# A change to a kernel

A Trainium2 kernel in raw Bass. Each change is traced through the code before it is run; then its result is given, and at the end why.

## The inputs

From the reference program:

~~~python
D_MODEL = 1024
BATCH = 1
SEQ = 256
DEPTH = 2
GRID_W = 64
MEM_LEN = 256
HEAD_DIM = 64
Q_BLOCK = 128
ROPE_THETA = 10000.0
LN_EPS = 1e-5
RMS_EPS = 1e-6
NA_HEADS = 4
NA_ROWS = 8
NA_COLS = 16
GQA_HEADS = 8
GQA_KV_HEADS = 2
GQA_GROUP = GQA_HEADS // GQA_KV_HEADS
MLA_HEADS = 4
MLA_Q_RANK = 256
MLA_KV_RANK = 128
MLA_NOPE = 64
MLA_ROPE = 32
MLA_V = 64
N_BRANCH = 3
A_WIDTH = NA_HEADS * HEAD_DIM
B_WIDTH = GQA_HEADS * HEAD_DIM
C_WIDTH = MLA_HEADS * MLA_V
IN_SPLITS = (A_WIDTH, A_WIDTH, A_WIDTH,
             B_WIDTH, GQA_KV_HEADS * HEAD_DIM, GQA_KV_HEADS * HEAD_DIM,
             MLA_Q_RANK, MLA_KV_RANK, MLA_ROPE,
             N_BRANCH * D_MODEL)
IN_COLS = sum(IN_SPLITS)
MEM_HEADS = 4
MEM_HEAD_DIM = D_MODEL // MEM_HEADS
D_FF = ((8 * D_MODEL // 3 + 127) // 128) * 128
N_EXPERTS = 8
TOP_K = 2
N_DENSE = (DEPTH + 1) // 2
N_MOE = DEPTH // 2
ALPHA = (2 * DEPTH) ** 0.25
BETA = (8 * DEPTH) ** -0.25
ATT_HEADS = D_MODEL // HEAD_DIM
MAX_REACH = 2048
def setup_inputs(seed=0):
    out = dict(first_inputs(seed))
    for name, value in second_inputs(seed + 1).items():
        if name != "x":
            out[name + "_2"] = value
    return out
def setup_inputs(seed=0):
    import zlib
    import numpy as np
    out = dict(_drawn_inputs(seed))
    spreads = {}
    factors = {'na_rpb': 2.83,
     'gqa_q_norm': 8.0,
     'gqa_k_norm': 8.0,
     'mla_q_norm': 4.377,
     'mla_kv_norm': 3.814,
     'ssm_a_re_2': 200.0,
     'ssm_glu_b_2': 8.0,
     'ssm_a_im_2': 30.76,
     'ssm_log_dt_2': 34.648,
     'ssm_b_re_2': 42.792,
     'ssm_b_im_2': 42.856,
     'ssm_c_re_2': 43.44,
     'ssm_c_im_2': 42.568}
    for name, (base, spread) in spreads.items():
        noise = np.random.default_rng([zlib.crc32(name.encode()), seed]).standard_normal(out[name].shape)
        drawn = base * np.exp(spread * noise) if base else spread * noise
        out[name] = jnp.asarray(drawn.astype(out[name].dtype))
    for name, factor in factors.items():
        out[name] = (out[name] * factor).astype(out[name].dtype)
    return out
~~~

## The kernel

This version passes the check below. Parts that the changes do not touch are left out, as marked.

~~~python
from contextlib import ExitStack, contextmanager
import numpy as np
import concourse.bass as bass
from concourse import mybir
ALU = mybir.AluOpType
ACT = mybir.ActivationFunctionType
F32 = mybir.dt.float32
U32 = mybir.dt.uint32
AX = mybir.AxisListType
P = 128
T = 256
NT = T // P
D = 1024
KD = D // P
DEPTH = 2
GRID_W = 64
# ... lines 17 to 20 left out
NA_HEADS, NA_COLS = 4, 16
# ... lines 22 to 25 left out
D_FF = ((8 * D // 3 + 127) // 128) * 128
KF = D_FF // P
N_EXPERTS = 8
# ... lines 29 to 41 left out
EVEN_IN, EVEN_OUT = 5120, 1536
POOL_W = 2048
POOL_WINDOWS = (2, 4, 8, 16)
NEG = -1.0e30
TWO_PI_HI = 6.28125
TWO_PI_LO = 2 * np.pi - TWO_PI_HI
# ... lines 48 to 57 stand in the diff
C_END = 1896
TILE_AT = [(m // 2) % 4 + 4 * (2 * (m // 8) + m % 2) for m in range(SSM_TILES)]
def weight_tiles(k_tiles, widths, group):
    off, out = 0, []
    for c, w in enumerate(widths):
# ... lines 63 to 69 left out
class Line:
    def __init__(self, eng, sems):
        self.eng, self.sems = eng, sems
        self.seen, self.reg, self.per = {}, None, {}
# ... lines 74 to 77 left out
    def at(self, name, count):
        return self.sems(name), self.value(name, count)
    def next(self, name, k=1):
        self.seen[name] = self.seen.get(name, 0) + k
        return self.at(name, self.seen[name])
    def passed(self, name, k=1):
        self.seen[name] = self.seen.get(name, 0) + k
    @contextmanager
    def loop(self, n, per):
        before = dict(self.seen)
        self.per = per
        with self.eng.Fori(0, n) as reg:
            self.reg = reg
            yield reg
            self.reg = None
        for k, v in self.seen.items():
            d = v - before.get(k, 0)
            if d:
                assert per.get(k, 0) == d, (k, d, per.get(k))
                self.seen[k] += (n - 1) * d
# ... lines 98 to 100 left out
        self.next, self.uses = 0, [0] * n
        self.order = list(range(n))
    def emptied(self, b):
        return f"{self.name}{b}_emptied"
def program(nc, d, out, stop=None):
    ctx = ExitStack()
    with ctx:
# ... lines 108 to 110 left out
        def sems(name):
            if name not in sem_table:
                sem_table[name] = ctx.enter_context(nc.semaphore(name))
            return sem_table[name]
        weights = sb("weights", [P, NSLOT, SLOT])
        h = sb("h", [P, NT, D])
        hT = sb("hT", [P, KD, T])
        big_flat = sb("big", [P, NT * EVEN_IN])
        att = sb("att", [P, 6144])
        prob = sb("prob", [P, 2, NT, T])
        probT = sb("probT", [P, 2, NT, T])
        bias = sb("bias", [P, 2, NT, T])
        norm_par = sb("norm_par", [P, 2, 2, D])
        head_gain = sb("head_gain", [P, 1024])
# ... lines 125 to 137 left out
        gate = sb("gate", [P, NT, N_EXPERTS + 1])
        tmp8 = sb("tmp8", [P, NT, N_EXPERTS])
        chosen = sb("chosen", [P, NT, N_EXPERTS])
        place = sb("place", [P, NT, N_EXPERTS + 1])
        most = sb("most", [P, 1])
        bias_values = sb("bias_values", [P, 2])
        most_i = sb("most_i", [P, 1], mybir.dt.int32)
        ssm_par = sb("ssm_par", [P, 3, SSM_TILES])
        ssm_s = sb("ssm_s", [P, 16, SSM_TILES])
        headT = att[:, 0:4096]
        yT = att[:, 4096:6144].rearrange("p (k t) -> p k t", t=T)
        big = big_flat[:, 0:NT * ZIN].rearrange("p (t n) -> p t n", t=NT)
        wide = big_flat[:, :].rearrange("p (t n) -> p t n", t=NT)
        ident = const[:, C_ID:C_ID + P]
# ... lines 152 to 164 stand in the diff
        ssm_c = att[:, 3072:4096].rearrange("p (c j n) -> p c j n", c=2, j=SSM_TILES)
        ssm_vec = att[:, 4096:5120].rearrange("p (c n) -> p c n", c=2)
        sinT = big_flat[:, 0:1024].rearrange("p (b i t) -> p b i t", b=2, i=2)
        cosT = big_flat[:, 1024:2048].rearrange("p (b i t) -> p b i t", b=2, i=2)
        rot_in = big_flat[:, 2048:3072].rearrange("p (c i t) -> p c i t", c=2, i=2)
# ... lines 170 to 193 left out
        pair_mem = [ctx.enter_context(nc.psum_tensor(f"pair{i}", [P, NT, 512], F32)) for i in range(2)]
        bank_mem = [ctx.enter_context(nc.psum_tensor(f"bank{i}", [P, 512], F32)) for i in range(4)]
        pairs = Banks("pair", 2, pair_mem)
        banks = Banks("bank", 4, bank_mem)
        jobs, tiles_used = {}, [0]
# ... lines 199 to 202 left out
        def on(stage):
            return STAGES.index(stage) < n_stages
        PER_EXPERT = {"banks_filled": HID_CHUNKS * 2 + 2, "pair0_emptied": 7, "pair1_emptied": 6,
                      "bank0_emptied": 3, "bank1_emptied": 3, "bank2_emptied": 3, "bank3_emptied": 2,
                      "silu_done": HID_CHUNKS}
# ... lines 208 to 216 stand in the diff
            filled = [0]
            slot_owed = [None]
            filling = [None]
            def mm(o, lhsT, rhs, **flags):
                ins = pe.matmul(o, lhsT, rhs, **flags)
                if slot_owed[0] is not None:
                    ins.then_inc(sems(slot_owed[0]), 1)
                    slot_owed[0] = None
                return ins
            def mm_t(o, src, identity):
                return mm(o, src, identity, is_transpose=True, start=True, stop=True)
            def begin(ring, name, late=False, b=None):
                if b is None:
                    b = ring.order[ring.next % len(ring.order)]
                    ring.next += 1
                if ring.uses[b]:
                    pe.wait_ge(*L.at(ring.emptied(b), ring.uses[b]))
                ring.uses[b] += 1
                if not late:
                    filled[0] += 1
                jobs[name] = (ring, b, filled[0], ring.uses[b])
                return ring.views[b]
            def end_late(ins, name):
                ring, b, _, use = jobs[name]
                filled[0] += 1
                jobs[name] = (ring, b, filled[0], use)
                end(ins)
            def end(ins):
                ins.then_inc(sems("banks_filled"), 1)
            def emptied(name):
                ring, b, _, use = jobs[name]
                return L.at(ring.emptied(b), use)
# ... lines 249 to 256 left out
            def next_tile():
                n = tiles_used[0]
                tiles_used[0] += 1
                s = n % NSLOT
                pe.wait_ge(*L.at(f"slot{s}_landed", 16 * (n // NSLOT + 1)))
                return s
            def product(name, lhsT, k_tiles, widths, group):
                tiles = weight_tiles(k_tiles, widths, group)
                outs = []
                for c, k0, nk, w, _ in tiles:
                    s = next_tile()
                    n_out = -(-w // 512)
                    if k0 == 0:
                        outs = [begin(pairs, (name, c * n_out + i)) for i in range(n_out)]
# ... lines 271 to 281 left out
                    else:
                        ins.then_inc(sems(f"slot{s}_used"), 1)
# ... lines 284 to 320 left out
            def heads(name, specs, filler=iter(()), steps=2, before=lambda i: None, behind=lambda i: None):
                n = len(specs)
                for i in range(n + 2):
                    filling[0] = (name, min(i, n - 1))
                    before(i)
                    if i < n:
                        qk, v, width, natural = specs[i]
# ... lines 328 to 427 left out
            def cross(l):
# ... lines 429 to 440 left out
                pe.wait_ge(*emptied((("hT", "mem", l), KD - 2)))
# ... lines 442 to 456 left out
            def ffn_body(name):
                for c in range(HID_CHUNKS + 1):
# ... lines 459 to 467 left out
                    if c:
                        pe.wait_ge(*emptied((name, "up", c - 1)))
# ... lines 470 to 475 left out
                pe.wait_ge(*emptied((name, "hidT", HID_CHUNKS - 1)))
                pe.wait_ge(*emptied((name, "hidT", HID_CHUNKS - 2)))
                outs = [begin(pairs, (name, "down", i)) for i in range(2)]
                k0 = 0
                for g, nk in enumerate(DOWN_GROUPS):
                    s = next_tile()
                    for i in range(2):
                        for t in range(NT):
                            for k in range(nk):
                                at = k * 1024 + 512 * i
                                ins = mm(outs[i][:, t, :], hidT[:, k0 + k, t * P:(t + 1) * P],
                                                weights[:, s, at:at + 512],
                                                start=(k0 + k == 0), stop=(k0 + k == KF - 1))
                        if g == len(DOWN_GROUPS) - 1 and i == 0:
                            end(ins)
                    ins.then_inc(sems(f"slot{s}_used"), 1)
# ... lines 492 to 555 stand in the diff
                with L.loop(n, per):
                    body()
                assert filled[0] - before[0] == per["banks_filled"]
                more = n - 1
                filled[0] += more * (filled[0] - before[0])
                for ring, b in ((pairs, before[1]), (banks, before[2])):
                    for i in range(ring.n):
                        step = ring.uses[i] - b[i]
                        assert per[ring.emptied(i)] == step, (ring.name, i, step)
                        ring.uses[i] += more * step
                tiles_used[0] += more * (tiles_used[0] - before[3])
                pairs.next = banks.next = 0
            def counts():
                c = {"banks_filled": filled[0]}
                for ring in (pairs, banks):
                    c.update({ring.emptied(i): ring.uses[i] for i in range(ring.n)})
                return c
            def moe():
# ... lines 574 to 576 left out
                mm(o[:, 0:8], upper, chosen[:, 0, :], start=True, stop=True)
                mm(o[:, 8:16], ones, chosen[:, 0, :], start=True, stop=False)
                mm(o[:, 8:16], upper, chosen[:, 1, :], start=False, stop=True)
                mm(o[:, 16:24], ones, chosen[:, 0, :], start=True, stop=False)
                end(mm(o[:, 16:24], ones, chosen[:, 1, :], start=False, stop=True))
# ... lines 582 to 603 stand in the diff
                if l == 1:
                    pe.wait_ge(*L.next("router_landed", 16))
                pe.wait_ge(*emptied((("hT", "ffn", l), KD - 2)))
                if l == 0:
                    ffn_body(("ffn", 0))
# ... lines 609 to 616 left out
            def even():
# ... lines 618 to 630 left out
                def before(i):
# ... lines 632 to 653 left out
                outs, names = [], []
# ... lines 655 to 764 left out
            def filled(name):
                return L.at("banks_filled", jobs[name][2])
            def bank(name):
                ring, b, _, _ = jobs[name]
                return ring.views[b], sems(ring.emptied(b))
            def emptied(name):
                ring, b, _, use = jobs[name]
                return L.at(ring.emptied(b), use)
# ... lines 773 to 776 left out
        def _(ve):
# ... lines 778 to 783 left out
            def copy(name, dst, src=lambda o: o[:, :, :]):
                ve.wait_ge(*filled(name))
                o, free = bank(name)
                ve.tensor_copy(dst, src(o)).then_inc(free, 1)
# ... lines 788 to 918 left out
            def mixer(l):
# ... lines 920 to 986 left out
                for b, branch in enumerate(("pa", "pb", "pc")):
                    for c in range(2):
# ... lines 989 to 991 left out
                        o, free = bank(((branch, l), c))
# ... lines 993 to 995 left out
                        else:
                            ve.tensor_tensor(g, g, o[:, :, :], ALU.mult).then_inc(free, 1)
# ... lines 998 to 1024 left out
            def route():
                ve.wait_ge(*filled(("router", 1)))
                o, free = bank(("router", 1))
                ve.tensor_copy(logit[:, :, :], o[:, 0:NT * 8].rearrange("p (t n) -> p t n", t=NT)).then_inc(free, 1)
# ... lines 1029 to 1058 left out
                ve.wait_ge(*filled(("places",)))
                o, free = bank(("places",))
                ve.tensor_tensor(place[:, :, 0:8], o[:, 0:16].rearrange("p (t n) -> p t n", t=NT), chosen[:, :, :],
                                 ALU.mult)
                ve.tensor_reduce(most[:, :], o[:, 16:24], AX.X, ALU.max).then_inc(free, 1)
                ve.wait_ge(*emptied(("places",)))
# ... lines 1065 to 1102 stand in the diff
                link(ve.tensor_scalar(h[:, :, :], h[:, :, :], ALPHA, None, ALU.mult))
# ... lines 1104 to 1117 stand in the diff
                    with L.loop(N_EXPERTS, PER_EXPERT) as ex:
                        ffn_body(("ffn", 1), bass.ds(ex, 1))
# ... lines 1120 to 1130 stand in the diff
                for c in range(HID_CHUNKS + 1):
                    if c < HID_CHUNKS:
                        ve.wait_ge(*L.next("silu_done"))
                        ve.wait_ge(*filled((name, "up", c)))
                        o, free = bank((name, "up", c))
                        ve.tensor_tensor(hid[:, c % 2, :, :], silu[:, c % 2, :, :], o[:, :, 256:512], ALU.mult)\
                          .then_inc(free, 1)
# ... lines 1138 to 1140 left out
                for i in range(2):
                    ve.wait_ge(*filled((name, "down", i)))
                    o, free = bank((name, "down", i))
                    for t in range(NT):
                        hc = h[:, t, 512 * i:512 * i + 512]
                        ins = ve.scalar_tensor_tensor(hc, o[:, t, :], gate[:, t, col], hc, ALU.mult, ALU.add)
                    ins.then_inc(free, 1)
            def ffn(l):
                copies(("hT", "ffn", l), hT, KD)
                if l == 0:
# ... lines 1151 to 1153 left out
                    for i in range(2):
                        ve.wait_ge(*emptied((("ffn", 0), "down", i)))
# ... lines 1156 to 1160 left out
            def even():
# ... lines 1162 to 1176 left out
                def store(name, m):
                    ve.wait_ge(*filled(name))
                    o, free = bank(name)
# ... lines 1180 to 1182 left out
                    ins.then_inc(free, 1)
# ... lines 1184 to 1202 left out
                o, free = bank((("glu",), 0))
# ... lines 1204 to 1323 left out
            def odd():
# ... lines 1325 to 1332 left out
                for gi in range(4):
                    ta = att[:, 4096 + 1024 * (gi % 2):5120 + 1024 * (gi % 2)].rearrange("p (t n) -> p t n", t=NT)
                    ve.wait_ge(*filled((("pw", gi), 0)))
                    o, free = bank((("pw", gi), 0))
# ... lines 1337 to 1366 left out
        def _(act):
            L = Line(act, sems)
            filled, bank, emptied = consumer(L)
            def transposed(name, m):
                act.wait_ge(*filled((name, "probT", m)))
                o, free = bank((name, "probT", m))
# ... lines 1373 to 1381 left out
            def streamed(where):
                for product in ended_in.get(where, ()):
                    act.wait_ge(*filled(product))
                    o, free = bank(product)
                    act.activation(beside(product), o[:, :, :], ACT.Copy).then_inc(free, 1)
            def exps(name, n, scale, masked):
                for i in range(n + 1):
# ... lines 1389 to 1392 left out
                    ring, b, _, _ = jobs[(name, "score", i)]
                    for t in range(NT):
                        p = prob[:, i % 2, t, :]
                        src = p if masked else ring.views[b][:, t * T:(t + 1) * T]
                        ins = act.activation(p, src, ACT.Exp, bias=smax[:, i % 2, t:t + 1],
                                             scale=1.0 if masked else scale, accum_out=ssum[:, i % 2, t:t + 1])
                    ins.then_inc(sems("exp_done") if masked else sems(ring.emptied(b)), 1)
# ... lines 1400 to 1402 left out
            def copies(name, dst, k_tiles):
                for j in k_tiles:
                    act.wait_ge(*filled((name, j)))
                    o, free = bank((name, j))
                    at = j - k_tiles[0]
                    act.activation(dst[:, at:at + 2, :], o[:, :].rearrange("p (k t) -> p k t", t=T), ACT.Copy)\
                       .then_inc(free, 1)
# ... lines 1410 to 1412 left out
            def gates(name, chunks, func, dst):
                for c in chunks:
                    act.wait_ge(*filled((name, c)))
                    o, free = bank((name, c))
                    act.activation(dst(c), o[:, :, :], func).then_inc(free, 1)
            def ffn_body(name):
                for c in range(HID_CHUNKS):
                    act.wait_ge(*filled((name, "up", c)))
                    o, _ = bank((name, "up", c))
                    act.activation(silu[:, c % 2, :, :], o[:, :, 0:256], ACT.Silu).then_inc(sems("silu_done"), 1)
            root()
            for l in range(DEPTH):
# ... lines 1425 to 1441 left out
                if on(f"ffn{l}"):
                    if l == 0:
                        ffn_body(("ffn", l))
                    else:
                        act.wait_ge(*L.next("top_gap"))
# ... lines 1447 to 1459 stand in the diff
                    root()
            if on("even"):
                root()
                dt, re, im, rho, tau, k, sn, cs = [ssm_s[:, i, :] for i in range(8)]
# ... lines 1464 to 1484 left out
                for b in range(SSM_TILES // 2):
# ... lines 1486 to 1493 left out
                    act.activation(S, C, ACT.Identity, bias=bias_values[:, 0:1]).then_inc(sems("turns_ready"), 1)
# ... lines 1495 to 1515 left out
        def _(gp):
            L = Line(gp, sems)
            filled, bank, emptied = consumer(L)
# ... lines 1519 to 1521 left out
            def norm_params():
# ... lines 1523 to 1526 left out
                gp.dma_start(norm_par[:, n % 2, :, :].rearrange("p a n -> p (a n)"),
                             d["norms"][n:n + 1, :].to_broadcast([P, 2 * D])).then_inc(sems(f"norm_par{n % 2}_landed"), 16)
# ... lines 1529 to 1534 left out
            for l in range(DEPTH):
                if on(f"mix{l}"):
# ... lines 1537 to 1540 left out
                    for i in range(NA_HEADS):
# ... lines 1542 to 1545 left out
                        gp.dma_start(bias[:, i % 2, :, :], d["bias"][l, i].rearrange("p (t k) -> p t k", t=NT))\
                          .then_inc(sems(f"bias{i % 2}_landed"), 16)
# ... lines 1548 to 1555 left out
            if on("even"):
                gp.wait_ge(*L.at("normed", 7))
                gp.dma_start(att[:, 2048:4096], d["ssm_w"]).then_inc(sems("ssm_w_landed"), 16)
# ... lines 1559 to 1564 left out
                for b in range(SSM_TILES // 2):
# ... lines 1566 to 1572 left out
                    gp.tensor_tensor(ssm_state[:, 1, :, :], ta, tb, ALU.add).then_inc(sems("im_ready"), 1)
                    gp.wait_ge(*L.next("im_ready"))
            if on("odd"):
                gp.wait_ge(*L.at("normed", 9))
                gp.dma_start(att[:, 4096:6144], d["window"]).then_inc(sems("window_landed"), 16)
# ... lines 1578 to 1581 left out
        def _(sp):
            L = Line(sp, sems)
            n = [0]
            def load(src, width):
                i = n[0]
                n[0] += 1
                s = i % NSLOT
                if i >= NSLOT:
                    sp.wait_ge(*L.at(f"slot{s}_used", i // NSLOT))
                sp.dma_start(weights[:, s, 0:width], src).then_inc(sems(f"slot{s}_landed"), 16)
            def stream(src, k_tiles, widths, group):
                for c, k0, nk, w, off in weight_tiles(k_tiles, widths, group):
                    load(src[:, off:off + nk * w], nk * w)
            def expert(up, down):
                for c in range(HID_CHUNKS):
                    load(up[:, c * 4096:(c + 1) * 4096], 4096)
                k0 = 0
# ... lines 1599 to 1604 stand in the diff
            sp.dma_start(const[:, :], d["const"]).then_inc(sems("const_landed"), 16)
            sp.wait_ge(*L.next("first_norm_landed", 16))
            for l in range(DEPTH):
                if on(f"mix{l}"):
                    stream(d["w_in"][l], KD, Z_WIDTHS, KD)
# ... lines 1610 to 1618 left out
                    stream(d["mem_wq"][l], KD, [512] * 2, KD)
                    stream(kv[:, 3 * KD * 512:], KD, [512], KD)
                    stream(d["mem_wo"][l], KD, [512] * 2, KD)
                if on(f"ffn{l}"):
# ... lines 1623 to 1633 stand in the diff
                stream(d["glu"], 4, [512], 4)
                stream(d["even_out_ssm"], 4, [512] * 2, 4)
            if on("odd"):
                stream(d["odd_in"], KD, [512] * 8, KD)
# ... lines 1638 to 1642 left out
            sp.wait_ge(*L.at("normed", n_norms))
            sp.dma_start(out.rearrange("a (t p) n -> p (a t) n", p=P), h[:, :, :]).then_inc(sems("out_stored"), 16)
            sp.wait_ge(sems("out_stored"), 16)
# ... lines 1646 to 1648 left out
    out, at = np.empty((P, k // P * n), w.dtype), 0
    starts = [sum(widths[:c]) for c in range(len(widths))]
    for c, k0, nk, width, off in weight_tiles(k // P, widths, group):
# ... lines 1652 to 1658 left out
def _window_index():
    rows = T // GRID_W
    r, c = np.arange(T) // GRID_W, np.arange(T) % GRID_W
    first = np.clip(c - NA_COLS // 2, 0, GRID_W - NA_COLS)
# ... lines 1663 to 1669 left out
def _constants():
# ... lines 1671 to 1673 left out
    row, col = (t // GRID_W).astype(np.float32), (t % GRID_W).astype(np.float32)
# ... lines 1675 to 1678 left out
    for at, rot in ((C_COSB, HD), (C_COSC, ROPE_C)):
# ... lines 1680 to 1688 left out
    count = sum(((delta >= 0) & (delta <= w) & (delta % dil == 0)).astype(np.float32)
# ... lines 1690 to 1705 left out
def _layout(i):
# ... lines 1707 to 1749 left out
    for c, (bm, cm) in enumerate(((a["ssm_b_re_2"][0], a["ssm_c_re_2"][0]), (a["ssm_b_im_2"][0], a["ssm_c_im_2"][0]))):
        vb = w[:, 0].reshape(P, 2, 4, P)
        vc = w[:, 1].reshape(P, 2, SSM_TILES, 32)
        for g in range(32):
            j, half = g // 2, g % 2
# ... lines 1755 to 1771 left out
~~~

## The check

Each version is built for the chip and then run in the instruction-level simulator with its race detector on. The run must end, and the outputs must be finite and agree with the reference within bounds. A version can fail by a data race, a semaphore race, a deadlock, NaN or inf, wrong values, a read of memory that it has not written, or a refusal by the build. The simulator fills memory that was never written with NaN and refuses most reads of bytes that still belong to an earlier tile. The race detector takes semaphore waits and drains, with what follows from them, as order. Queue order serves between TensorE's matmuls and transposes, except in the row-tile case below; on another engine it does not order a compute instruction's write after an earlier compute instruction's read, whatever the distance. It also counts as data races, when nothing orders them, two engines on one PSUM bank and 32-partition quadrant, reads included; two matmuls from different row tiles of one tiling mode into one bank and quadrant; and two Pool instructions in which different Q7 cores both read or both write the same 16 partitions, the cores being counted from each operand's start partition. A wait on an engine's compute instruction covers its earlier compute instructions. Most reads of SBUF or PSUM bytes last written under another tensor's name are refused, padding included.

## Change 1, to the kernel above

~~~diff
--- before.py
+++ after.py
@@ -48,10 +48,18 @@
 TURN = 6.2831845
 ROUND = 1.5 * 2.0 ** 23
 TWO_PI = 2 * np.pi
-SLOT = 5120
-NSLOT = 4
+SLOT = 4096
+NSLOT = 5
 HID_CHUNKS = D_FF // 256
-DOWN_GROUPS = [5, 5, 4, 4, 4]
+DOWN_GROUPS = [3, 3, 3, 3, 2, 2, 2, 2, 2]
+QUAD = 32
+N_GROUPS, GROUP, PASSES = 2, 4, 3
+SHARED = GROUP - 1
+FEW = PASSES * QUAD
+SLOTS = PASSES * P
+FEW_DOWN = [4, 4, 4, 4, 4, 2]
+FEW_TILES = N_GROUPS * GROUP * (HID_CHUNKS + len(FEW_DOWN))
+ALL_TILES = NSLOT + N_EXPERTS * (HID_CHUNKS + len(DOWN_GROUPS))
 C_ID, C_COSB, C_SINB, C_COSC, C_SINC, C_COS2, C_SIN2, C_DMASK, C_DMUL = 0, 128, 192, 256, 288, 320, 336, 352, 864
 C_TIME, C_IOTA8 = 1376, 1632
 C_UPPER, C_ONES = 1640, 1768
@@ -152,13 +160,16 @@
         hidT = big_flat[:, 0:KF * T].rearrange("p (k t) -> p k t", t=T)
         hid = big_flat[:, KF * T:KF * T + 1024].rearrange("p (b t n) -> p b t n", b=2, t=NT)
         silu = att[:, 0:1024].rearrange("p (b t n) -> p b t n", b=2, t=NT)
-        hidT_few = big_flat[:, 0:KF * P].rearrange("p (k t) -> p k t", t=P)
-        h_rows = att[:, 1024:3072].rearrange("p (t n) -> p t n", t=NT)
-        few_T = att[:, 3072:4096].rearrange("p (k t) -> p k t", t=P)
-        few_y = att[:, 4096:5120]
-        pick = att[:, 5120:5376].rearrange("p (t n) -> p t n", t=NT)
-        pick_gated = att[:, 5376:5632].rearrange("p (t n) -> p t n", t=NT)
-        put_T = att[:, 5632:5888]
+        few_hidT = big_flat[:, 0:KF * SLOTS]
+        few_hid = big_flat[:, KF * SLOTS:KF * SLOTS + 2 * PASSES * 256].rearrange("p (b q n) -> p b q n", b=2, q=PASSES)
+        h_rows = att[:, 0:2048].rearrange("p (t n) -> p t n", t=NT)
+        few_T = att[:, 2048:2048 + KD * SLOTS].rearrange("p (k s) -> p k s", s=SLOTS)
+        pick = att[:, 5120:5120 + NT * SLOTS].rearrange("p (t s) -> p t s", t=NT)
+        hT_flat = hT[:, :, :].rearrange("p k t -> p (k t)")
+        put_T = hT_flat[:, 0:PASSES * T].rearrange("p (q t) -> p q t", t=T)
+        pick_gated = hT_flat[:, PASSES * T:PASSES * T + NT * SLOTS].rearrange("p (t s) -> p t s", t=NT)
+        few_silu = head_gain[:, :].rearrange("p (b n) -> p b n", n=256)
+        few_y = [buf.rearrange("p b t n -> p (b t n)") for buf in (prob, probT, bias)]
         hv = headT.rearrange("p (n t) -> p n t", t=T)
         mergedA = att[:, 0:2048].rearrange("p (t n) -> p t n", t=NT)
         ssm_b = att[:, 2048:3072].rearrange("p (c j n) -> p c j n", c=2, j=4)
@@ -208,9 +219,13 @@
         for s in range(NSLOT):
             PER_EXPERT[f"slot{s}_landed"] = 16 * 4
             PER_EXPERT[f"slot{s}_used"] = 4
-        PER_FEW = dict(PER_EXPERT, banks_filled=HID_CHUNKS * 2 + 7, pair0_emptied=8, pair1_emptied=7,
-                       bank0_emptied=4, bank1_emptied=4, bank2_emptied=3, bank3_emptied=3, picks_ready=1)
-        surplus = {}
+        EACH = {"banks_filled": N_EXPERTS * PER_EXPERT["banks_filled"]}
+        EACH.update({k: N_EXPERTS * v for k, v in PER_EXPERT.items() if k.endswith("_emptied")})
+        IN_FEW = {"banks_filled": N_GROUPS * (3 * HID_CHUNKS + HID_CHUNKS + 1 + 4 + 8 + 1 + 4),
+                  "pair0_emptied": 13, "pair1_emptied": 13, "bank0_emptied": 25, "bank1_emptied": 25,
+                  "bank2_emptied": 24, "bank3_emptied": 24}
+        def to_come(name, count):
+            return max(EACH[name], IN_FEW[name]) - count
         @block.tensor
         def _(pe):
             L = Line(pe, sems)
@@ -492,64 +507,96 @@
                     k0 += nk
                 pe.wait_ge(*L.at(f"slot{s}_used", tiles_used_at(s)))
                 pe.sem_inc(sems("banks_filled"), 1)
-            def gather_few(name):
-                for g in range(2):
-                    o = begin(banks, (name, g))
-                    for kk in range(4):
-                        k = 4 * g + kk
-                        for t in range(NT):
-                            ins = mm(o[:, kk * P:(kk + 1) * P], h_rows[:, t, k * P:(k + 1) * P], pick[:, t, :],
-                                     start=(t == 0), stop=(t == NT - 1))
+            def quads(o, part, nk, shared, own, at, width, more=(True, True)):
+                for k in range(nk):
+                    for j in range(GROUP):
+                        s = own if j < SHARED else shared
+                        ins = mm(o[QUAD * j:QUAD * j + QUAD, :], part(k)[:, QUAD * j:QUAD * j + QUAD],
+                                 weights[:, s, at + k * width:at + k * width + 512],
+                                 start=(more[0] and k == 0), stop=(more[1] and k == nk - 1))
+                        yield k, j, ins
+            def few_gather(g):
+                pe.wait_ge(*L.next("picks_ready"))
+                for k in range(KD):
+                    o = begin(banks, ("few_T", g, k))
+                    for t in range(NT):
+                        ins = mm(o[:, 0:SLOTS], h_rows[:, t, k * P:(k + 1) * P], pick[:, t, :],
+                                 start=(t == 0), stop=(t == NT - 1))
                     end(ins)
-            def few_body():
-                o = begin(banks, ("few", "put"))
-                for t in range(NT):
-                    ins = mm_t(o[:, t * P:(t + 1) * P], pick_gated[:, t, :], ident)
+            def few_hidden_T(g, c):
+                buf = few_hid[:, c % 2, :, :]
+                pe.wait_ge(*emptied(("few_up", g, c, PASSES - 1)))
+                if c < HID_CHUNKS - 1:
+                    o = begin(pairs, ("few_hidT", g, c)).rearrange("p t n -> p (t n)")
+                    halves = [o[:, i * SLOTS:(i + 1) * SLOTS] for i in range(2)]
+                else:
+                    halves = [begin(banks, ("few_hidT", g, c, i))[:, 0:SLOTS] for i in range(2)]
+                for i, half in enumerate(halves):
+                    for q in range(PASSES):
+                        ins = mm_t(half[:, q * P:(q + 1) * P], buf[:, q, i * P:(i + 1) * P], ident)
+                    if c == HID_CHUNKS - 1 or i == 1:
+                        end(ins)
+            def few_group(g):
+                o = begin(pairs, ("few_put", g)).rearrange("p t n -> p (t n)")
+                for q in range(PASSES):
+                    for t in range(NT):
+                        ins = mm_t(o[:, q * T + t * P:q * T + (t + 1) * P], pick_gated[:, t, q * P:(q + 1) * P], ident)
                 end(ins)
-                pe.wait_ge(*emptied(("few_gather", 0)))
-                pe.wait_ge(*emptied(("few_gather", 1)))
-                for c in range(HID_CHUNKS + 1):
-                    if c < HID_CHUNKS:
-                        s = next_tile()
-                        o = begin(pairs, ("few", "up", c))
-                        for k in range(KD):
-                            ins = mm(o[:, 0, :], few_T[:, k, :], weights[:, s, k * 512:(k + 1) * 512],
-                                     start=(k == 0), stop=(k == KD - 1))
+                pe.wait_ge(*emptied(("few_T", g, KD - 1)))
+                for c in range(HID_CHUNKS):
+                    shared = next_tile()
+                    for q in range(PASSES):
+                        own = next_tile()
+                        o = begin(banks, ("few_up", g, c, q))
+                        for k, j, ins in quads(o, lambda k: few_T[:, k, q * P:(q + 1) * P], KD, shared, own, 0, 512):
+                            if (k, j) == (KD - 1, SHARED - 1):
+                                ins.then_inc(sems(f"slot{own}_used"), 1)
                         end(ins)
-                        slot_owed[0] = f"slot{s}_used"
-                    if c:
-                        pe.wait_ge(*emptied(("few", "up", c - 1)))
-                        o = begin(banks, ("few", "hidT", c - 1))
+                        if q == 0 and c:
+                            few_hidden_T(g, c - 1)
+                    slot_owed[0] = f"slot{shared}_used"
+                whole = [begin(pairs, ("few_down", g, q), late=True) for q in range(2)]
+                names = [[("few_down", g, q)] * 2 for q in range(2)] + [[("few_down", g, 2, i) for i in range(2)]]
+                outs = [[whole[q][:, i, :] for i in range(2)] for q in range(2)]
+                outs.append([begin(banks, names[2][i], late=True)[:, :] for i in range(2)])
+                k0 = 0
+                for n, nk in enumerate(FEW_DOWN):
+                    last = n == len(FEW_DOWN) - 1
+                    if last:
                         for i in range(2):
-                            ins = mm_t(o[:, i * P:(i + 1) * P], hid[:, (c - 1) % 2, 0, i * P:(i + 1) * P], ident)
+                            pe.wait_ge(*emptied(("few_hidT", g, HID_CHUNKS - 1, i)))
+                    shared = next_tile()
+                    for q in range(PASSES):
+                        own = next_tile()
+                        for i in range(2):
+                            def part(k):
+                                at = (k0 + k) * SLOTS + q * P
+                                return few_hidT[:, at:at + P]
+                            for k, j, ins in quads(outs[q][i], part, nk, shared, own, 512 * i, 1024, (n == 0, last)):
+                                if (i, k, j) == (1, nk - 1, SHARED - 1):
+                                    ins.then_inc(sems(f"slot{own}_used"), 1)
+                            if last and (i == 1 or q == 2):
+                                end_late(ins, names[q][i])
+                    if last:
+                        slot_owed[0] = f"slot{shared}_used"
+                    else:
+                        ins.then_inc(sems(f"slot{shared}_used"), 1)
+                    if n == 0:
+                        few_hidden_T(g, HID_CHUNKS - 1)
+                    k0 += nk
+            def few_sum(g):
+                pe.wait_ge(*emptied(("few_put", g)))
+                for q in range(2):
+                    pe.wait_ge(*emptied(("few_down", g, q)))
+                for i in range(2):
+                    pe.wait_ge(*emptied(("few_down", g, 2, i)))
+                for i in range(2):
+                    for t in range(NT):
+                        o = begin(banks, ("few_sum", g, i, t))
+                        for q in range(PASSES):
+                            ins = mm(o[:, :], put_T[:, q, t * P:(t + 1) * P], few_y[q][:, 512 * i:512 * i + 512],
+                                     start=(q == 0), stop=(q == PASSES - 1))
                         end(ins)
-                pe.wait_ge(*emptied(("few", "hidT", HID_CHUNKS - 1)))
-                pe.wait_ge(*emptied(("few", "hidT", HID_CHUNKS - 2)))
-                outs = [begin(pairs, ("few", "down", i)) for i in range(2)]
-                k0 = 0
-                for g, nk in enumerate(DOWN_GROUPS):
-                    s = next_tile()
-                    for i in range(2):
-                        for k in range(nk):
-                            at = k * 1024 + 512 * i
-                            ins = mm(outs[i][:, 0, :], hidT_few[:, k0 + k, :], weights[:, s, at:at + 512],
-                                     start=(k0 + k == 0), stop=(k0 + k == KF - 1))
-                        if g == len(DOWN_GROUPS) - 1:
-                            end(ins)
-                    if g < len(DOWN_GROUPS) - 1:
-                        ins.then_inc(sems(f"slot{s}_used"), 1)
-                    k0 += nk
-                slot_owed[0] = f"slot{s}_used"
-                pe.wait_ge(*L.next("picks_ready"))
-                gather_few("few_gather_next")
-                pe.wait_ge(*emptied(("few", "put")))
-                for i in range(2):
-                    pe.wait_ge(*emptied(("few", "down", i)))
-                    o = begin(pairs, ("few", "sum", i))
-                    for t in range(NT):
-                        ins = mm(o[:, t, :], put_T[:, t * P:(t + 1) * P], few_y[:, 512 * i:512 * i + 512],
-                                 start=True, stop=True)
-                    end(ins)
             def loop_experts(n, per, body):
                 before = (filled[0], list(pairs.uses), list(banks.uses), tiles_used[0])
                 pairs.next = banks.next = 0
@@ -582,22 +629,46 @@
                 pe.wait_ge(*L.next("count_ready"))
                 largest = pe.value_load(most_i[0:1, 0:1], min_val=0, max_val=T)
                 start = (counts(), list(pairs.uses), list(banks.uses), tiles_used[0], dict(L.seen))
-                with pe.If(largest < P + 1):
-                    pairs.next = banks.next = 0
-                    pe.wait_ge(*L.next("picks_ready"))
-                    gather_few("few_gather")
-                    loop_experts(N_EXPERTS, PER_FEW, few_body)
-                few = (counts(), list(pairs.uses), list(banks.uses), dict(L.seen))
+                def begun():
+                    return {k: v - start[0][k] for k, v in counts().items()}
+                pairs.next = banks.next = 0
+                with pe.If(largest < FEW + 1):
+                    few_gather(0)
+                    few_group(0)
+                    few_gather(1)
+                    few_sum(0)
+                    few_group(1)
+                    few_sum(1)
+                    assert begun() == IN_FEW, begun()
+                    for i in range(2):
+                        for t in range(NT):
+                            pe.wait_ge(*emptied(("few_sum", 1, i, t)))
+                    pe.sem_inc(sems("banks_filled"), to_come("banks_filled", IN_FEW["banks_filled"]))
+                    for s in range(NSLOT):
+                        more = sum((start[3] + n) % NSLOT == s for n in range(FEW_TILES, ALL_TILES))
+                        pe.sem_inc(sems(f"slot{s}_landed"), 16 * more)
+                        pe.sem_inc(sems(f"slot{s}_used"), more)
+                few_seen = dict(L.seen)
                 filled[0] = start[0]["banks_filled"]
                 pairs.uses, banks.uses, tiles_used[0], L.seen = start[1], start[2], start[3], start[4]
                 with pe.Else():
+                    for _ in range(NSLOT):
+                        s = next_tile()
+                        pe.sem_inc(sems(f"slot{s}_used"), 1)
                     loop_experts(N_EXPERTS, PER_EXPERT, lambda: ffn_body(("ffn", 1)))
-                    surplus.update({k: few[0][k] - v for k, v in counts().items()})
+                    assert begun() == EACH, begun()
                     for i in range(2):
                         ring, b, _, _ = jobs[("ffn", 1), "down", i]
                         pe.wait_ge(*L.at(ring.emptied(b), ring.uses[b]))
-                    pe.sem_inc(sems("banks_filled"), surplus["banks_filled"])
-                filled[0], pairs.uses, banks.uses, L.seen = few[0]["banks_filled"], few[1], few[2], few[3]
+                    if to_come("banks_filled", EACH["banks_filled"]):
+                        pe.sem_inc(sems("banks_filled"), to_come("banks_filled", EACH["banks_filled"]))
+                filled[0] = start[0]["banks_filled"] + max(EACH["banks_filled"], IN_FEW["banks_filled"])
+                for ring in (pairs, banks):
+                    for i in range(ring.n):
+                        name = ring.emptied(i)
+                        ring.uses[i] = start[0][name] + max(EACH[name], IN_FEW[name])
+                assert tiles_used[0] == start[3] + ALL_TILES
+                L.seen = few_seen
             def ffn(l):
                 pe.wait_ge(*L.next("normed"))
                 transpose_rows(("hT", "ffn", l), lambda t, k: h[:, t, k * P:(k + 1) * P], KD)
@@ -1065,38 +1136,51 @@
                 link(ve.tensor_scalar(place[:, :, 0:8], place[:, :, 0:8], 1.0, None, ALU.subtract))
                 ve.tensor_copy(most_i[:, :], most[:, :]).then_inc(sems("count_ready"), 1)
                 ve.wait_ge(*L.next("count_ready"))
-            def picks(col):
+            def picks(g):
                 slots = const[:, C_TIME:C_TIME + P]
                 for t in range(NT):
-                    ve.tensor_scalar(pick[:, t, :], slots, place[:, t, col], None, ALU.is_equal)
-                    ins = ve.tensor_scalar(pick_gated[:, t, :], slots, place[:, t, col], gate[:, t, col],
-                                           ALU.is_equal, ALU.mult)
+                    for q in range(PASSES):
+                        for e, a, n, first in ((GROUP * g + q, q * P, FEW, 0),
+                                               (GROUP * g + SHARED, q * P + FEW, QUAD, QUAD * q)):
+                            ve.tensor_scalar(pick[:, t, a:a + n], slots[:, first:first + n], place[:, t, e:e + 1], None,
+                                             ALU.is_equal)
+                            ins = ve.tensor_scalar(pick_gated[:, t, a:a + n], slots[:, first:first + n],
+                                                   place[:, t, e:e + 1], gate[:, t, e:e + 1], ALU.is_equal, ALU.mult)
                 ins.then_inc(sems("picks_ready"), 1)
                 L.passed("picks_ready")
-            def few_copies(name):
-                for g in range(2):
-                    copy((name, g), few_T[:, 4 * g:4 * g + 4, :], lambda o: o[:, :].rearrange("p (k t) -> p k t", t=P))
-            def few_body(ex):
-                copy(("few", "put"), put_T, lambda o: o[:, 0:T])
-                picks(bass.ds(ex + 1, 1))
-                for c in range(HID_CHUNKS + 1):
-                    if c < HID_CHUNKS:
-                        ve.wait_ge(*L.next("silu_done"))
-                        ve.wait_ge(*filled(("few", "up", c)))
-                        o, free = bank(("few", "up", c))
-                        ve.tensor_tensor(hid[:, c % 2, 0, :], silu[:, c % 2, 0, :], o[:, 0, 256:512], ALU.mult)\
-                          .then_inc(free, 1)
-                    if c:
-                        copy(("few", "hidT", c - 1), hidT_few[:, 2 * c - 2:2 * c, :],
-                             lambda o: o[:, 0:T].rearrange("p (k t) -> p k t", t=P))
+            def few_gathered(g):
+                for k in range(KD):
+                    copy(("few_T", g, k), few_T[:, k, :], lambda o: o[:, 0:SLOTS])
+            def few_group(g):
+                copy(("few_put", g), put_T.rearrange("p q t -> p (q t)"),
+                     lambda o: o.rearrange("p t n -> p (t n)")[:, 0:PASSES * T])
+                if g + 1 < N_GROUPS:
+                    picks(g + 1)
+                for c in range(HID_CHUNKS):
+                    for q in range(PASSES):
+                        ve.wait_ge(*L.next("few_silu_done"))
+                        ve.wait_ge(*filled(("few_up", g, c, q)))
+                        o, free = bank(("few_up", g, c, q))
+                        ve.tensor_tensor(few_hid[:, c % 2, q, :], few_silu[:, (PASSES * c + q) % 4, :], o[:, 256:512],
+                                         ALU.mult).then_inc(free, 1)
+                        if q == 0 and c:
+                            copy(("few_hidT", g, c - 1), few_hidT[:, 2 * (c - 1) * SLOTS:2 * c * SLOTS],
+                                 lambda o: o.rearrange("p t n -> p (t n)")[:, 0:2 * SLOTS])
+                at = 2 * (HID_CHUNKS - 1) * SLOTS
                 for i in range(2):
-                    copy(("few", "down", i), few_y[:, 512 * i:512 * i + 512], lambda o: o[:, 0, :])
-                few_copies("few_gather_next")
+                    copy(("few_hidT", g, HID_CHUNKS - 1, i), few_hidT[:, at + i * SLOTS:at + (i + 1) * SLOTS],
+                         lambda o: o[:, 0:SLOTS])
+                for q in range(2):
+                    copy(("few_down", g, q), few_y[q], lambda o: o.rearrange("p t n -> p (t n)"))
                 for i in range(2):
-                    ve.wait_ge(*filled(("few", "sum", i)))
-                    o, free = bank(("few", "sum", i))
-                    hc = h[:, :, 512 * i:512 * i + 512]
-                    ve.tensor_tensor(hc, hc, o[:, :, :], ALU.add).then_inc(free, 1)
+                    copy(("few_down", g, 2, i), few_y[2][:, 512 * i:512 * i + 512], lambda o: o[:, :])
+            def few_sum(g):
+                for i in range(2):
+                    for t in range(NT):
+                        ve.wait_ge(*filled(("few_sum", g, i, t)))
+                        o, free = bank(("few_sum", g, i, t))
+                        hc = h[:, t, 512 * i:512 * i + 512]
+                        ve.tensor_tensor(hc, hc, o[:, :], ALU.add).then_inc(free, 1)
             def moe():
                 ve.tensor_copy(h_rows, h[:, :, :]).then_inc(sems("rows_ready"), 1)
                 ve.wait_ge(*L.next("rows_ready"))
@@ -1104,14 +1188,20 @@
                 route()
                 largest = ve.value_load(most_i[0:1, 0:1], min_val=0, max_val=T)
                 start = dict(L.seen)
-                with ve.If(largest < P + 1):
-                    picks(slice(0, 1))
-                    few_copies("few_gather")
-                    with L.loop(N_EXPERTS, PER_FEW) as ex:
-                        few_body(ex)
+                with ve.If(largest < FEW + 1):
+                    picks(0)
+                    few_gathered(0)
+                    few_group(0)
+                    few_gathered(1)
+                    few_sum(0)
+                    few_group(1)
+                    few_sum(1)
                     for i in range(2):
-                        ring, b, _, use = jobs[("few", "sum", i)]
-                        ve.wait_ge(*L.at(ring.emptied(b), use + (N_EXPERTS - 1) * PER_FEW[ring.emptied(b)]))
+                        for t in range(NT):
+                            ve.wait_ge(*emptied(("few_sum", 1, i, t)))
+                    for name, n in IN_FEW.items():
+                        if name != "banks_filled" and to_come(name, n):
+                            ve.sem_inc(sems(name), to_come(name, n))
                 few = dict(L.seen)
                 L.seen = start
                 with ve.Else():
@@ -1120,11 +1210,11 @@
                     for i in range(2):
                         ring, b, _, use = jobs[("ffn", 1), "down", i]
                         ve.wait_ge(*L.at(ring.emptied(b), use + (N_EXPERTS - 1) * PER_EXPERT[ring.emptied(b)]))
-                    for name in surplus:
-                        if name != "banks_filled" and surplus[name]:
-                            ve.sem_inc(sems(name), surplus[name])
+                    for name, n in EACH.items():
+                        if name != "banks_filled" and to_come(name, n):
+                            ve.sem_inc(sems(name), to_come(name, n))
                     for name in few:
-                        if few[name] - L.seen.get(name, 0):
+                        if few[name] - L.seen.get(name, 0) > 0:
                             ve.sem_inc(sems(name), few[name] - L.seen.get(name, 0))
                 L.seen = few
             def ffn_body(name, col):
@@ -1447,13 +1537,14 @@
                         act.activation(rstd[:, :, 1], rstd[:, :, 0], ACT.Exp).then_inc(sems("second_exp"), 1)
                         act.wait_ge(*L.next("count_ready"))
                         largest = act.value_load(most_i[0:1, 0:1], min_val=0, max_val=T)
-                        with act.If(largest < P + 1):
-                            with L.loop(N_EXPERTS, PER_FEW):
+                        with act.If(largest < FEW + 1):
+                            for g in range(N_GROUPS):
                                 for c in range(HID_CHUNKS):
-                                    act.wait_ge(*filled(("few", "up", c)))
-                                    o, _ = bank(("few", "up", c))
-                                    act.activation(silu[:, c % 2, 0, :], o[:, 0, 0:256], ACT.Silu)\
-                                       .then_inc(sems("silu_done"), 1)
+                                    for q in range(PASSES):
+                                        act.wait_ge(*filled(("few_up", g, c, q)))
+                                        o, _ = bank(("few_up", g, c, q))
+                                        act.activation(few_silu[:, (PASSES * c + q) % 4, :], o[:, 0:256], ACT.Silu)\
+                                           .then_inc(sems("few_silu_done"), 1)
                         with act.Else():
                             with L.loop(N_EXPERTS, PER_EXPERT):
                                 ffn_body(("ffn", l))
@@ -1599,6 +1690,17 @@
                 for nk in DOWN_GROUPS:
                     load(down[:, k0 * 1024:(k0 + nk) * 1024], nk * 1024)
                     k0 += nk
+            def few_tiles():
+                for g in range(N_GROUPS):
+                    mine = [GROUP * g + SHARED] + [GROUP * g + q for q in range(PASSES)]
+                    for c in range(HID_CHUNKS):
+                        for e in mine:
+                            yield d["moe_up"][e][:, c * 4096:(c + 1) * 4096], 4096
+                    k0 = 0
+                    for nk in FEW_DOWN:
+                        for e in mine:
+                            yield d["moe_down"][e][:, k0 * 1024:(k0 + nk) * 1024], nk * 1024
+                        k0 += nk
             sp.dma_start(h[:, :, :], d["x"].rearrange("(t p) n -> p t n", p=P)).then_inc(sems("x_landed"), 16)
             sp.dma_start(norm_par[:, 0, :, :].rearrange("p a n -> p (a n)"), d["norms"][0:1, :].to_broadcast([P, 2 * D]))\
               .then_inc(sems("first_norm_landed"), 16)
@@ -1623,11 +1725,24 @@
                     if l == 0:
                         expert(d["ffn_up"][0], d["ffn_down"][0])
                     else:
-                        before = n[0]
-                        with L.loop(N_EXPERTS, PER_EXPERT) as ex:
-                            expert(d["moe_up"][bass.ds(ex, 1)].rearrange("e p n -> p (e n)"),
-                                   d["moe_down"][bass.ds(ex, 1)].rearrange("e p n -> p (e n)"))
-                        n[0] += (N_EXPERTS - 1) * (n[0] - before)
+                        first = n[0]
+                        order = list(few_tiles())
+                        for src, width in order[:NSLOT]:
+                            load(src, width)
+                        sp.wait_ge(*L.next("count_ready"))
+                        largest = sp.value_load(most_i[0:1, 0:1], min_val=0, max_val=T)
+                        with sp.If(largest < FEW + 1):
+                            for src, width in order[NSLOT:]:
+                                load(src, width)
+                            assert n[0] == first + FEW_TILES
+                        n[0] = first + NSLOT
+                        with sp.Else():
+                            before = n[0]
+                            with L.loop(N_EXPERTS, PER_EXPERT) as ex:
+                                expert(d["moe_up"][bass.ds(ex, 1)].rearrange("e p n -> p (e n)"),
+                                       d["moe_down"][bass.ds(ex, 1)].rearrange("e p n -> p (e n)"))
+                            n[0] += (N_EXPERTS - 1) * (n[0] - before)
+                        assert n[0] == first + ALL_TILES
             if on("even"):
                 stream(d["even_in"], KD, [512] * 10, KD)
                 stream(d["even_out_att"], KD, [512] * 2, KD)
~~~

### Trace

1. Hunks in order.
 - Constants: SLOT 5120→4096, NSLOT 4→5, nine DOWN_GROUPS; new FEW=96, SLOTS=384, FEW_DOWN, FEW_TILES, ALL_TILES.
 - Views: `few_hidT` and `few_hid` in `big_flat`; `h_rows`, `few_T`, `pick` in `att`; `put_T`, `pick_gated` in `hT`; `few_silu` in `head_gain`; `few_y` in `prob`, `probT`, `bias`.
 - Counts: PER_FEW and `surplus` go; EACH, IN_FEW and `to_come` come.
 - TensorE: `quads`, `few_gather`, `few_hidden_T`, `few_group`, `few_sum`.
 - TensorE `moe()`: threshold 97, five tiles discarded in Else, balancing increments.
 - VectorE: `picks(g)`, copies, sums, balancing.
 - ScalarE: `few_up` Silu, `few_silu_done`.
 - Sync: `few_tiles`, five preloads, then If/Else loads.

2. Space. `weights` was 4·5120 = 20480 columns and is 5·4096 = 20480, so it does not grow. In `att`, `h_rows` ends at 2048, `few_T` at 2048+8·384 = 5120 and `pick` at 5888, under 6144. In `hT`, 768+768 = 1536 of 2048. D_FF is 2816, so KF=22 and HID_CHUNKS=11; `few_hidT` takes 8448 and `few_hid` 1536, total 9984 of 10240. Each `few_y` is 2·2·256 = 1024. All fit. Some streams' widths and groups are left out; the printed ones need at most 8·512 = 4096.

3. Do the tile totals agree? DOWN_GROUPS sums to 12+10 = 22. Per expert 11+9 = 20 tiles, 4 per slot, matching `16 * 4` and `4`. FEW_TILES = 8·17 = 136 and ALL_TILES = 5+160 = 165. In Else, Sync loads 5+160 and TensorE discards 5 then uses 160. The totals agree.

4. Do the build's assertions on IN_FEW hold? Pairs per group: put 1, `few_hidT` 10, down 2 = 13; two groups give 26, or 13 each. Banks per group: 8+33+2+2+4 = 49; 98 in all, or 25, 25, 24, 24 on an identity ring order. `banks_filled` per group: put 1, gather 8, up 33, hidT 10+2, down 4, sum 4 = 62; the formula gives 33+11+1+4+8+1+4 = 62. The assertion is met.

5. Is `quads` legal? It writes M=32 at output partitions 32j with K=128, so only the column tile varies. The Trainium skill's PSUM page says different column tiles may access one bank at the same time, and that `first_mm` clears bits per bank and quadrant. Each quadrant's first product has `start` at k=0, so interleaving the four j leaves the other sums alone. Each write is 512 columns, one bank. The transposes in `few_put` and `few_hidT` start at multiples of 128, so none crosses column 512.

6. Does the tile order match between Sync and TensorE? `mine` is expert 4g+3, then 4g, 4g+1, 4g+2. TensorE takes `shared = next_tile()`, then three `own`. The order matches, in the down part also.

7. Are slots released before they are wanted? Take the first tile of the few branch as tile 0 in slot a; the base does not matter, since only differences modulo 5 count.
 Chunk c=0: shared is tile 0 (slot a), own tiles are 1, 2, 3 (slots a+1, a+2, a+3). Each own slot is released by `ins.then_inc(sems(f"slot{own}_used"), 1)` at (7, 2). The shared slot gets only `slot_owed[0] = f"slot{shared}_used"`, after the last q.
 That name is spent only in `mm`: `ins = pe.matmul(...)`, then `ins.then_inc(sems(slot_owed[0]), 1)`. So the increment rides on the next matmul TensorE issues.

8. Chunk c=1. `shared = next_tile()` takes tile 4 (slot a+4), one of the five preloads, so its wait passes. Then q=0 does `own = next_tile()`: tile 5, slot (a+5) mod 5 = a. `next_tile` emits `pe.wait_ge(*L.at(f"slot{s}_landed", ...))` for it before any matmul. `few_hidden_T(g, 0)` comes only after q=0's `quads`.
 So TensorE stands at a wait for tile 5 with the increment of slot a still attached to a matmul behind that wait.

9. Can tile 5 land anyway? Sync's sixth load, the first of `order[NSLOT:]`, runs `sp.wait_ge(*L.at(f"slot{s}_used", i // NSLOT))`. That count includes tile 0's release. Earlier uses of slot a leave it one short, because the preload of tile 0 already needed all of them.
 Does another increment fill the gap? The balancing `pe.sem_inc(sems(f"slot{s}_used"), more)` sits at the end of the branch, behind the stuck wait. Else's `sem_inc` is not executed. Neither `next_tile` nor `begin` spends `slot_owed`. Sync waits for TensorE and TensorE for Sync.

10. A middle chunk repeats this: shared 4c and the next chunk's first own 4(c+1)+1 = 4c+5 share a slot. So does chunk 10 into the first down group. Within the down part, a shared slot of any group but the last is released directly by `ins.then_inc(sems(f"slot{shared}_used"), 1)`, so those trips would run; the last group's debt is paid by `few_gather(1)` or `few_sum(1)`, whose matmuls take no tile. The fault is confined to the up chunks.

11. Is the few branch taken? It needs the largest expert count below 97. With 256 rows and top 2 of 8, the mean is 512/8 = 64. The exact router counts cannot be formed from the printed lines, but a maximum up to 96 is plausible. Otherwise Else runs: its five waits are on preloaded tiles, and each `sem_inc` releases a slot at once.

12. Remaining places, briefly. Each Silu of `few_up` waits on `filled`; the same bank's previous use was emptied by the VectorE product four uses or fewer earlier, and four `few_silu` buffers rotate. `pick_gated` is written in `hT` after VectorE waited on `places`, issued behind the router products. For group 1, `few_y` is rewritten after `few_down` of group 1, whose products stand behind `few_sum(0)`. The end balance adds `slot_landed` before `slot_used` per slot, so the next load into that slot follows both. Loads into `head_gain` are in lines left out.

13. Weighing. The one fault found is the circular wait at tile 5 of the few branch: certain whenever that branch is taken, independent of timing, and ahead of any result from it. The only route past it is a router count of 97 or more. A deadlock is the likely end.

Verdict before the run: it deadlocks (chance of passing: 9 in 100).

### Result

The version deadlocked.

~~~text
DeadlockException: Deadlock detected!
simulate(): machine quiescent with 17 timeline(s) still parked — deadlock:
  core 0 I-10372: parked on SemWait { wait: SyncWait { sync_type: semaphore, id: 102, ant_name: Some("banks_filled"), wait_mode: sem_ge_imm, wait_value: Some(303), wait_reg: None }, receive_overhead_ns: 8 }
  core 0 I-10811: parked on SemWait { wait: SyncWait { sync_type: semaphore, id: 101, ant_name: Some("normed"), wait_mode: sem_ge_imm, wait_value: Some(7), wait_reg: None }, receive_overhead_ns: 8 }
  core 0 I-11046: parked on SemWait { wait: SyncWait { sync_type: semaphore, id: 112, ant_name: Some("slot2_used"), wait_mode: sem_ge_imm, wait_value: Some(15), wait_reg: None }, receive_overhead_ns: 0 }
[cut]
~~~

## Trying a fix

Steps 7 to 10 found this fault. The message's wait on `slot2_used` for 15 fits Sync's load 77, since 77 // 5 = 15 and 77 % 5 = 2; that is tile 5 if the branch's first tile is 72. The `banks_filled` 303 and `normed` 7 waits are likely downstream; the list is cut.

~~~diff
--- before.py
+++ after.py
@@ -508,7 +508,7 @@
                 pe.wait_ge(*L.at(f"slot{s}_used", tiles_used_at(s)))
                 pe.sem_inc(sems("banks_filled"), 1)
-            def quads(o, part, nk, shared, own, at, width, more=(True, True)):
+            def quads(o, part, nk, shared, own, at, width, more=(True, True), order=tuple(range(GROUP))):
                 for k in range(nk):
-                    for j in range(GROUP):
+                    for j in order:
                         s = own if j < SHARED else shared
                         ins = mm(o[QUAD * j:QUAD * j + QUAD, :], part(k)[:, QUAD * j:QUAD * j + QUAD],
@@ -549,11 +549,12 @@
                         own = next_tile()
                         o = begin(banks, ("few_up", g, c, q))
-                        for k, j, ins in quads(o, lambda k: few_T[:, k, q * P:(q + 1) * P], KD, shared, own, 0, 512):
-                            if (k, j) == (KD - 1, SHARED - 1):
-                                ins.then_inc(sems(f"slot{own}_used"), 1)
+                        for k, j, ins in quads(o, lambda k: few_T[:, k, q * P:(q + 1) * P], KD, shared, own, 0, 512,
+                                               order=(SHARED,) + tuple(range(SHARED))):
+                            if (q, k, j) == (PASSES - 1, KD - 1, SHARED):
+                                ins.then_inc(sems(f"slot{shared}_used"), 1)
                         end(ins)
+                        slot_owed[0] = f"slot{own}_used"
                         if q == 0 and c:
                             few_hidden_T(g, c - 1)
-                    slot_owed[0] = f"slot{shared}_used"
                 whole = [begin(pairs, ("few_down", g, q), late=True) for q in range(2)]
                 names = [[("few_down", g, q)] * 2 for q in range(2)] + [[("few_down", g, 2, i) for i in range(2)]]
~~~

The shared tile's last read now precedes three own products, so it carries the release itself and tile 5 can land. Each own slot is owed instead; the next matmul stands behind at most the next two tiles, while that slot is wanted five tiles later. Every tile is still released once and every instruction carries one increment. The remaining risk is a race or wrong value further on in the few branch, such as in `head_gain`, which the deadlock hid. Chance of passing: 77 in 100.

The patched version passed the check.

The run confirms that the few branch now reaches its end with agreeing outputs; the patched version was not run on a chip. The patch cures the fault: the shared release no longer stands behind tile 5. It gives up the direct release of the own tiles in all three passes, now owed to the next matmul. Reordering and deferring in pass 2 alone would be another place to mend; neither hunk was run alone.

## Why change 1 failed

A release that rides on the next matmul must not be one that a tile wait ahead of that matmul needs. The rule comes from the code: `mm` alone spends `slot_owed`, and Sync's load into a slot waits on `slot{s}_used`. The replaced `few_body` deferred releases too, but took at most one tile, of the next slot, before its next matmul. A chip that takes the few branch would hang as well, because the code's waits are circular.

The trace in hindsight. Steps 7 to 9 decided the case and hold. The recounts of steps 3, 4 and 10 hold as well. Step 11 left open whether the few branch is taken; the runs settle it, since the patch changes only lines used in that branch and the deadlock went. Step 12 left loads into `head_gain` to lines left out, and the patched version's run showed no fault there. Step 12 also named the product as what emptied the earlier use of each `few_up` bank; for the first four of a group it is a VectorE copy or addition, which leaves the order as it stated. Step 10's claim about the down groups was not reached in the failing version; the patched version ran through them.

To carry over. When a change makes a loop take several ring slots before its first matmul, and a release rides on the next matmul, count the tiles taken in between: if they come round to the owed slot, the loader and the consumer wait on each other.
